# A change to a kernel

A Trainium2 kernel in Tile. Each change is traced through the code before it is run; then its result is given, and at the end why.

## The reference

~~~python
import jax, jax.numpy as jnp
from jax import lax
import numpy as np
D_MODEL = 1024
BATCH = 1
SEQ = 256
DEPTH = 2
N_META = 16
BLOCK = 128
N_PAD = BLOCK - N_META
FOX_HEADS = 8
FOX_HEAD_DIM = D_MODEL // 16
FOX_WIDTH = FOX_HEADS * FOX_HEAD_DIM
GLA_HEADS = 4
GLA_WIDTH = D_MODEL // 2
GLA_DV = GLA_WIDTH // GLA_HEADS
GLA_DK = GLA_DV // 2
GLA_KWIDTH = GLA_HEADS * GLA_DK
GLA_GATE_RANK = 16
GLA_GATE_TEMP = 16.0
D_FF = ((8 * D_MODEL // 3 + 127) // 128) * 128
RMS_EPS = 1e-6
SPLIT_SIZES = (FOX_WIDTH, FOX_WIDTH, FOX_WIDTH, FOX_HEADS, GLA_KWIDTH, GLA_KWIDTH, GLA_WIDTH, GLA_GATE_RANK, GLA_WIDTH, D_MODEL, D_MODEL)
N_IN = 3 * FOX_WIDTH + FOX_HEADS + 2 * GLA_KWIDTH + 2 * GLA_WIDTH + GLA_GATE_RANK + 2 * D_MODEL
kernel_name = "hybrid_fox_gla_macaron_meta"
def rmsnorm(x, gain):
    xf = x.astype(jnp.float32)
    y = xf * lax.rsqrt(jnp.mean(xf * xf, axis=-1, keepdims=True) + RMS_EPS)
    return (y * gain.astype(jnp.float32)).astype(x.dtype)
def swiglu(h, w_gu, w_down):
    gate, up = jnp.split(h @ w_gu, 2, axis=-1)
    return (jax.nn.silu(gate) * up) @ w_down
def to_heads(t, n_heads):
    b, l, _ = t.shape
    return t.reshape(b, l, n_heads, -1).transpose(0, 2, 1, 3)
def from_heads(t):
    b, h, l, d = t.shape
    return t.transpose(0, 2, 1, 3).reshape(b, l, h * d)
def fox_attention(q, k, v, log_f, key_valid):
    lp = q.shape[2]
    cum = jnp.cumsum(log_f, axis=-1)
    scale = FOX_HEAD_DIM ** -0.5
    outs = []
    for start in range(0, lp, BLOCK):
        end = start + BLOCK
        s = jnp.einsum('bhqd,bhkd->bhqk', q[:, :, start:end], k[:, :, :end]).astype(jnp.float32) * scale
        s = s + cum[:, :, start:end, None] - cum[:, :, None, :end]
        qpos = jnp.arange(start, end)[:, None]
        kpos = jnp.arange(end)[None, :]
        allowed = (kpos <= qpos) & (key_valid[None, :end] | (kpos == qpos))
        p = jax.nn.softmax(jnp.where(allowed, s, -jnp.inf), axis=-1)
        outs.append(jnp.einsum('bhqk,bhkd->bhqd', p.astype(v.dtype), v[:, :, :end]))
    return jnp.concatenate(outs, axis=2)
def gla_chunked(q, k, v, log_a):
    b, h, lp, dk = q.shape
    dv = v.shape[-1]
    n = lp // BLOCK
    def to_chunks(t):
        return jnp.moveaxis(t.reshape(b, h, n, BLOCK, t.shape[-1]), 2, 0)
    causal = jnp.tril(jnp.ones((BLOCK, BLOCK), dtype=bool))[:, :, None]
    def step(state, inp):
        qi, ki, vi, ai = inp
        cb = jnp.cumsum(ai, axis=2)
        qf, kf, vf = qi.astype(jnp.float32), ki.astype(jnp.float32), vi.astype(jnp.float32)
        inter = jnp.einsum('bhtk,bhkv->bhtv', qf * jnp.exp(cb), state)
        diff = cb[:, :, :, None, :] - cb[:, :, None, :, :]
        decay = jnp.exp(jnp.where(causal, diff, -jnp.inf))
        att = jnp.einsum('bhtk,bhsk,bhtsk->bhts', qf, kf, decay)
        intra = jnp.einsum('bhts,bhsv->bhtv', att, vf)
        last = cb[:, :, -1:, :]
        new_state = jnp.exp(last[:, :, 0, :, None]) * state + jnp.einsum('bhsk,bhsv->bhkv', kf * jnp.exp(last - cb), vf)
        return new_state, (inter + intra).astype(vi.dtype)
    s0 = jnp.zeros((b, h, dk, dv), jnp.float32)
    _, o = lax.scan(step, s0, (to_chunks(q), to_chunks(k), to_chunks(v), to_chunks(log_a)))
    return jnp.moveaxis(o, 0, 2).reshape(b, h, lp, dv)
def token_mixer(h, key_valid, w_in, w_alpha_up, b_alpha, b_f, g_gla_out, w_fox_o, w_gla_o, w_out):
    valid = key_valid.astype(jnp.float32)[None, :, None]
    points = np.cumsum(SPLIT_SIZES)[:-1].tolist()
    fq, fk, fv, ff, gq, gk, gv, ga, gr, g_merge_a, g_merge_b = jnp.split(h @ w_in, points, axis=-1)
    log_f = jax.nn.log_sigmoid(ff.astype(jnp.float32) + b_f.astype(jnp.float32)) * valid
    o_fox = fox_attention(to_heads(fq, FOX_HEADS), to_heads(fk, FOX_HEADS), to_heads(fv, FOX_HEADS),
                          log_f.transpose(0, 2, 1), key_valid)
    log_a = jax.nn.log_sigmoid((ga @ w_alpha_up).astype(jnp.float32) + b_alpha.astype(jnp.float32)) * (valid / GLA_GATE_TEMP)
    gk = gk * valid.astype(gk.dtype)
    o_gla = gla_chunked(to_heads(gq * (GLA_DK ** -0.5), GLA_HEADS), to_heads(gk, GLA_HEADS),
                        to_heads(gv, GLA_HEADS), to_heads(log_a, GLA_HEADS))
    o_gla = rmsnorm(o_gla, g_gla_out.reshape(GLA_HEADS, 1, GLA_DV))
    o_gla = from_heads(o_gla) * jax.nn.silu(gr)
    y = jax.nn.sigmoid(g_merge_a) * (from_heads(o_fox) @ w_fox_o) + jax.nn.sigmoid(g_merge_b) * (o_gla @ w_gla_o)
    return y @ w_out
def setup_inputs(seed: int = 0) -> dict:
    key = jax.random.key(seed)
    ks = jax.random.split(key, 21)
    def nrm(k, shape, scale):
        return jax.random.normal(k, shape, jnp.float32) * scale
    def gain(k):
        return 1.0 + nrm(k, (DEPTH, D_MODEL), 0.02)
    return {
        "x": nrm(ks[0], (BATCH, SEQ, D_MODEL), 1.0),
        "meta_tokens": nrm(ks[1], (N_META, D_MODEL), 1.0),
        "w_in": nrm(ks[2], (DEPTH, D_MODEL, N_IN), D_MODEL ** -0.5),
        "w_alpha_up": nrm(ks[3], (DEPTH, GLA_GATE_RANK, GLA_KWIDTH), GLA_GATE_RANK ** -0.5),
        "b_alpha": nrm(ks[4], (DEPTH, GLA_KWIDTH), 0.1),
        "b_f": 2.0 + nrm(ks[5], (DEPTH, FOX_HEADS), 0.1),
        "g_gla_out": 1.0 + nrm(ks[6], (DEPTH, GLA_WIDTH), 0.02),
        "w_fox_o": nrm(ks[7], (DEPTH, FOX_WIDTH, D_MODEL), FOX_WIDTH ** -0.5),
        "w_gla_o": nrm(ks[8], (DEPTH, GLA_WIDTH, D_MODEL), GLA_WIDTH ** -0.5),
        "w_out": nrm(ks[9], (DEPTH, D_MODEL, D_MODEL), D_MODEL ** -0.5),
        "w_ffn1_gu": nrm(ks[10], (DEPTH, D_MODEL, 2 * D_FF), D_MODEL ** -0.5),
        "w_ffn1_down": nrm(ks[11], (DEPTH, D_FF, D_MODEL), D_FF ** -0.5),
        "w_ffn2_gu": nrm(ks[12], (DEPTH, D_MODEL, 2 * D_FF), D_MODEL ** -0.5),
        "w_ffn2_down": nrm(ks[13], (DEPTH, D_FF, D_MODEL), D_FF ** -0.5),
        "g_pre_ffn1": gain(ks[14]),
        "g_post_ffn1": gain(ks[15]),
        "g_pre_mix": gain(ks[16]),
        "g_post_mix": gain(ks[17]),
        "g_pre_ffn2": gain(ks[18]),
        "g_post_ffn2": gain(ks[19]),
    }
def reference(x, meta_tokens, w_in, w_alpha_up, b_alpha, b_f, g_gla_out, w_fox_o, w_gla_o, w_out,
              w_ffn1_gu, w_ffn1_down, w_ffn2_gu, w_ffn2_down,
              g_pre_ffn1, g_post_ffn1, g_pre_mix, g_post_mix, g_pre_ffn2, g_post_ffn2):
    b = x.shape[0]
    pad = jnp.zeros((b, N_PAD, D_MODEL), x.dtype)
    meta = jnp.broadcast_to(meta_tokens.astype(x.dtype)[None], (b, N_META, D_MODEL))
    h = jnp.concatenate([pad, meta, x], axis=1)
    key_valid = jnp.arange(h.shape[1]) >= N_PAD
    for l in range(DEPTH):
        h = h + 0.5 * rmsnorm(swiglu(rmsnorm(h, g_pre_ffn1[l]), w_ffn1_gu[l], w_ffn1_down[l]), g_post_ffn1[l])
        mix = token_mixer(rmsnorm(h, g_pre_mix[l]), key_valid, w_in[l], w_alpha_up[l], b_alpha[l], b_f[l],
                          g_gla_out[l], w_fox_o[l], w_gla_o[l], w_out[l])
        h = h + rmsnorm(mix, g_post_mix[l])
        h = h + 0.5 * rmsnorm(swiglu(rmsnorm(h, g_pre_ffn2[l]), w_ffn2_gu[l], w_ffn2_down[l]), g_post_ffn2[l])
    return h[:, BLOCK:]
_drawn_inputs = setup_inputs
def setup_inputs(seed=0):
    import zlib
    import numpy as np
    out = dict(_drawn_inputs(seed))
    spreads = {}
    factors = {'g_gla_out': 3.001, 'g_pre_ffn2': 3.949, 'g_post_ffn2': 5.633, 'b_f': 25.488}
    for name, (base, spread) in spreads.items():
        noise = np.random.default_rng([zlib.crc32(name.encode()), seed]).standard_normal(out[name].shape)
        drawn = base * np.exp(spread * noise) if base else spread * noise
        out[name] = __import__('jax').numpy.asarray(drawn.astype(out[name].dtype))
    for name, factor in factors.items():
        out[name] = (out[name] * factor).astype(out[name].dtype)
    return out
~~~

## The kernel

This version passes the check below. Parts that the changes do not touch are left out, as marked.

~~~python
from contextlib import ExitStack
import numpy as np
import concourse.bass as bass
import concourse.tile as tile
from concourse import mybir
from concourse._compat import with_exitstack
F32 = mybir.dt.float32
F32R = mybir.dt.float32r
I32 = mybir.dt.int32
AF = mybir.ActivationFunctionType
ALU = mybir.AluOpType
AX = mybir.AxisListType
P = 128
META = 16
SEQ = 256
NT = META + SEQ
D = 1024
KC = D // P
FH, FD = 8, 64
GH, GDK, GDV = 4, 64, 128
EPS = 1e-6
NEG = -1e30
LEVELS = (64, 32, 16, 8, 4, 2, 1)
WT, WS = 1024, 512
W_BUFS, S_BUFS = 4, 10
V_PRE1, V_POST1, V_PREM, V_POSTM, V_PRE2, V_POST2 = 0, 8, 16, 24, 32, 40
V_GLA, V_BA, V_BF, NV = 48, 52, 54, 55
C_ID, C_ONE, C_MASK, C_LVL = 0, 128, 130, 402
C_SEL = C_LVL + 128 * (len(LEVELS) + 1)
C_NH = C_SEL + 8
NC = C_NH + 4
B_SM, B_GK, B_GQ, B_FK, B_FQ, B_FV, B_GV, B_GR, B_MA, B_MB, NB_IN = 0, 1, 3, 5, 9, 13, 17, 21, 25, 33, 41
TILES = ((0, 16), (16, 128), (144, 128))
@with_exitstack
def hybrid_kernel(ctx: ExitStack, tc: tile.TileContext, xT, w_in, w_al, w_fg, w_o, w_gu1, w_dn1, w_gu2, w_dn2, vecs, consts, out):
    nc = tc.nc
    depth = w_in.shape[0]
    NJ = w_gu1.shape[1] // 2
    cp = ctx.enter_context(tc.tile_pool(name="cp", bufs=1))
    wp = ctx.enter_context(tc.tile_pool(name="wp", bufs=4))
    sp = ctx.enter_context(tc.tile_pool(name="sp", bufs=2))
    ps = ctx.enter_context(tc.tile_pool(name="ps", bufs=2, space=bass.MemoryType.PSUM))
    BANKS = {"mm": 2, "pp": 2, "s": 3, "po": 1}
    def bank(tag):
        return ps.tile([P, 512], F32, tag=tag, name=tag, bufs=BANKS[tag])
    vec = cp.tile([P, depth, NV], F32, name="vec")
    nc.sync.dma_start(vec, vecs)
    h = cp.tile([P, KC, NT], F32, name="h")
    con = cp.tile([P, NC], F32, name="con")
    ident = con[:, C_ID : C_ID + P]
    one = con[:, C_ONE : C_ONE + 1]
    cmask = con[:, C_MASK : C_MASK + NT]
    nhalf = con[:, C_NH : C_NH + 4]
    ones = cp.tile([P, P], F32, name="ones")
    nc.gpsimd.memset(ones, 1.0)
    def follows(later, earlier, why):
        tc.add_manual_dep(later.ins, earlier.ins.name,
                          mybir.DependencyInfo(mybir.DependencyClass.NoSync, mybir.DependencyReason.DATA), reason=why)
    loaded = []
    def fetch(src, n=WT):
        w = wp.tile([P, WT], F32, tag="w", name="w", bufs=W_BUFS)
        nc.sync.dma_start(w[:, :n], src)
        return w
    def load_w(src, n=WT):
        return loaded.pop(0) if loaded else fetch(src, n)
    for i in range(4):
        nc.sync.dma_start(h[:, 2 * i : 2 * i + 2, :], xT[:, 2 * i : 2 * i + 2, :])
        loaded.append(fetch(w_gu1[0, i]))
    nc.scalar.dma_start(con, consts)
    held = []
    def split(w, a, b):
        n = b - a
        wh = wp.tile([P, WS], F32R, tag="wh", name="wh", bufs=S_BUFS)
        wl = wp.tile([P, WS], F32R, tag="wl", name="wl", bufs=S_BUFS)
        i = nc.scalar.copy(wh[:, :n], w[:, a:b])
        if held:
            held[1] += 1
            if held[1] >= S_BUFS:
                follows(i, held[0], "the operands of the products under way come first")
                held.clear()
        nc.vector.tensor_tensor(wl[:, :n], w[:, a:b], wh[:, :n].bitcast(F32), ALU.subtract)
        return wh, wl
    def mm3(o, w, col, x, start, stop):
        a, b = w[0][:, col : col + P], w[1][:, col : col + P]
        nc.tensor.matmul(o, a, x[0], start=start, stop=False)
        nc.tensor.matmul(o, a, x[1], start=False, stop=False)
        nc.tensor.matmul(o, b, x[0], start=False, stop=stop)
    def run(items, nk):
        def go(w, n):
            at = 0
            for a in range(0, n, WS):
                b = min(n, a + WS)
                s = split(w, a, b)
                for col in range(0, b - a, P):
                    o, x, k = items[at]
                    mm3(o, s, col, x, k == 0, k == nk - 1)
                    at += 1
        return go
    def block(src, o, xh, xl, c0):
        run([(o, (xh[:, c, c0:], xl[:, c, c0:]), c) for c in range(KC)], KC)(load_w(src), WT)
    def group(srcs, outs, xh, xl, c0):
        for i, src in enumerate(srcs):
            items = [(o, (xh[:, c, c0:], xl[:, c, c0:]), c) for c in (2 * i, 2 * i + 1) for o in outs]
            run(items, KC)(load_w(src), WT)
    def inv_rms(parts, n, factor):
        J = -(-n // P)
        while n % J:
            J += 1
        m = n // J
        st = bank("po")
        for i, part in enumerate(parts):
            for j in range(J):
                nc.tensor.matmul(st[:m, j : j + 1], part[:, j * m : (j + 1) * m], one, start=i == 0 and j == 0,
                                 stop=i == len(parts) - 1, skip_group_check=True)
        r = sp.tile([P, 4], F32, tag="r", name="r")
        rp = sp.tile([P, 4], F32, tag="rp", name="rp")
        dg = sp.tile([P, NT], F32, tag="dg", name="dg", bufs=1)
        q = 1.0 / (factor * factor)
        nc.vector.tensor_scalar(r[:m, :J], st[:m, :J], q / D, q * EPS, ALU.mult, ALU.add)
        nc.gpsimd.tensor_tensor(rp[:m, :J], r[:m, :J], nhalf[:m, :J], ALU.pow)
        d = dg[:m, :n].rearrange("p (j t) -> p j t", j=J)
        nc.vector.tensor_tensor(d, ident[:m, :m].unsqueeze(1).broadcast_to([m, J, m]),
                                rp[:m, :J].unsqueeze(2).broadcast_to([m, J, m]), ALU.mult)
        bc = bank("po")
        nc.tensor.matmul(bc[:, :n], ones[:m, :], dg[:m, :n], start=True, stop=True)
        return bc[:, :n]
    def prep(l, gcol, c0, yg=None, rb=None):
        n = NT - c0
        xh = cp.tile([P, KC, NT], F32R, tag="xh", name="xh")
        xl = cp.tile([P, KC, NT], F32R, tag="xl", name="xl")
        for c in range(KC):
            hc = h[:, c, c0:]
            if yg is not None:
                t = sp.tile([P, NT], F32, tag="t", name="t")
# ... lines 135 to 142 left out
        for c in range(KC):
            sq = sp.tile([P, NT], F32, tag="sq", name="sq", bufs=3)
# ... lines 145 to 149 left out
        rs = sp.tile([P, NT], F32, tag="rs", name="rs", bufs=1)
        nc.scalar.copy(rs[:, c0:], bc)
        return xh, xl, rs
    class Post:
        def __init__(self, l, gcol, n):
            self.l, self.g, self.n = l, gcol, n
            self.yg = cp.tile([P, KC, NT], F32, tag="yg", name="yg")
            self.acc = None
        def gain(self, m, o):
            nc.vector.tensor_scalar(self.yg[:, m, : self.n], o, vec[:, self.l, self.g + m : self.g + m + 1], None, ALU.mult)
        def add(self, m, o):
            n = self.n
            sq = sp.tile([P, NT], F32, tag="sq", name="sq", bufs=3)
            nc.scalar.activation(sq[:, :n], o, AF.Square)
            if m == KC - 1:
                self.parts, self.last = [self.acc, sq], o
                return
            self.gain(m, o)
            if m:
                nc.vector.tensor_tensor(sq[:, :n], self.acc[:, :n], sq[:, :n], ALU.add)
            self.acc = sq
        def done(self, factor):
            rb = inv_rms(self.parts, self.n, factor)
            self.gain(KC - 1, self.last)
            return self.yg, rb
    PAIRS = (("mm", "mm"), ("pp", "pp"), ("s", "s"))
    def ffn(l, w_gu, w_dn, xh, xl, rs, gcol, c0):
        n = NT - c0
        with tc.tile_pool(name="ffn", bufs=2) as fp:
            hh = fp.tile([P, NJ, NT], F32R, tag="hh", name="hh", bufs=1)
            hl = fp.tile([P, NJ, NT], F32R, tag="hl", name="hl", bufs=1)
            def act(j, pg, pu):
                tg = fp.tile([P, NT], F32, tag="tg", name="tg")
                nc.vector.tensor_tensor(tg[:, :n], pg, rs[:, c0:], ALU.mult)
                sg = fp.tile([P, NT], F32, tag="sg", name="sg")
                nc.scalar.activation(sg[:, :n], tg[:, :n], AF.Silu)
                tu = fp.tile([P, NT], F32, tag="tu", name="tu")
                nc.vector.tensor_tensor(tu[:, :n], pu, rs[:, c0:], ALU.mult)
                hd = fp.tile([P, NT], F32, tag="hd", name="hd")
                nc.vector.tensor_tensor(hd[:, :n], sg[:, :n], tu[:, :n], ALU.mult)
                nc.scalar.copy(hh[:, j, :n], hd[:, :n])
                nc.vector.tensor_tensor(hl[:, j, :n], hd[:, :n], hh[:, j, :n].bitcast(F32), ALU.subtract)
            o4 = [bank(t)[:, :n] for t in ("mm", "mm", "pp", "pp")]
            group([w_gu[l, i] for i in range(4)], o4, xh, xl, c0)
            act(0, o4[0], o4[2])
            act(1, o4[1], o4[3])
            for j in range(2, NJ):
                o2 = [bank(t)[:, :n] for t in PAIRS[j % 3]]
                for i in range(2):
                    block(w_gu[l, 2 * j + i], o2[i], xh, xl, c0)
                act(j, *o2)
            post = Post(l, gcol, n)
            for m in range(KC):
                o = bank("mm" if m % 2 else "pp")[:, :n]
                for k0 in range(0, NJ, 8):
                    k1 = min(NJ, k0 + 8)
                    w = load_w(w_dn[l, m, :, k0 * P : k1 * P], (k1 - k0) * P)
                    run([(o, (hh[:, k, :n], hl[:, k, :n]), k) for k in range(k0, k1)], NJ)(w, (k1 - k0) * P)
                post.add(m, o)
            return post.done(0.5)
    qa = cp.tile([104, FH, NT], F32, name="qa")
    ka = cp.tile([104, FH, NT], F32, name="ka")
    att = cp.tile([P, 2, 4, P], F32, name="att")
    att0 = cp.tile([META, 2, 2, META], F32, name="att0")
    nc.gpsimd.memset(qa[64:104], 0.0)
    nc.gpsimd.memset(ka[64:104], 0.0)
    nc.gpsimd.memset(att, 0.0)
    nc.gpsimd.memset(att0, 0.0)
    def head_marks():
        nc.scalar.copy(qa[64:72], con[64:72, C_SEL : C_SEL + 8].unsqueeze(2).broadcast_to([8, FH, NT]))
        nc.scalar.copy(ka[96:104], con[96:104, C_SEL : C_SEL + 8].unsqueeze(2).broadcast_to([8, FH, NT]))
    def mixer(l, xh, xl, rs, c0):
        n = NT - c0
        exps, late = [], []
        def act_exp(o, i, **k):
            exps.append(nc.scalar.activation(o, i, AF.Exp, **k))
        with tc.tile_pool(name="mix", bufs=1) as mp, tc.tile_pool(name="tmp", bufs=2) as tp:
            wal = mp.tile([16, GH * GDK], F32, name="wal")
            nc.sync.dma_start(wal, w_al[l])
            def scratch(shape, name):
                t = tp.tile([P, 832], F32, tag="p", name=name)
                k = int(np.prod(shape))
                t = t[:, :k]
                return t.rearrange("p (a b) -> p a b", a=shape[0]) if len(shape) == 2 else t
            first = ["s", "s", "s"]
            def block_of(b, c):
                o = bank(first.pop() if first else "mm")[:, : NT - c]
                block(w_in[l, b], o, xh, xl, c)
                return o
            o4 = [bank(t)[:, :NT] for t in ("mm", "mm", "pp", "pp")]
            group([w_in[l, i] for i in range(4)], o4, xh, xl, 0)
            sm = mp.tile([40, NT], F32, name="sm")
            gk = mp.tile([P, 2, NT], F32, name="gk")
            gq = mp.tile([P, 2, NT], F32, name="gq")
            G = mp.tile([P, 2, NT], F32, name="G")
            nc.vector.tensor_tensor(sm[0:16], o4[0][0:16], rs[0:16], ALU.mult)
            nc.vector.tensor_tensor(sm[32:40], o4[0][32:40], rs[32:40], ALU.mult)
            nc.vector.tensor_tensor(gk[:, 0, :], o4[1], rs, ALU.mult)
            nc.vector.tensor_tensor(gk[:, 1, :], o4[2], rs, ALU.mult)
            nc.vector.scalar_tensor_tensor(gq[:, 0, :], o4[3], GDK**-0.5, rs, ALU.mult, ALU.mult)
            def decays():
                a, b = scratch((3, NT), "lsa"), scratch((3, NT), "lsb")
                zs = [(sm[32:40], slice(32, 40), 2, V_BF)]
                for f in range(2):
                    z = bank("po")[:, :NT]
                    nc.tensor.matmul(z, wal[:, f * P : (f + 1) * P], sm[0:16], start=True, stop=True)
                    zs.append((z, slice(0, P), f, V_BA + f))
                for z, rows, f, col in zs:
                    bias = vec[rows, l, col : col + 1]
                    nc.scalar.activation(a[rows, f, :], z, AF.Abs, bias=bias)
                    nc.vector.tensor_scalar(b[rows, f, :], z, bias, 0.0, ALU.add, ALU.min)
                parts = ((slice(32, 40), 2, 3), (slice(0, P), 0, 2))
                for rows, f0, f1 in parts:
                    nc.scalar.activation(a[rows, f0:f1, :], a[rows, f0:f1, :], AF.Exp, scale=-1.0)
                for rows, f0, f1 in parts:
                    nc.scalar.activation(a[rows, f0:f1, :], a[rows, f0:f1, :], AF.Ln, bias=1.0)
                for rows, f0, f1 in parts:
                    nc.vector.tensor_tensor(b[rows, f0:f1, :], b[rows, f0:f1, :], a[rows, f0:f1, :], ALU.subtract)
                cf = a[32:40, 2, :]
                nc.vector.tensor_tensor_scan(cf, one[32:40].broadcast_to([8, NT]), b[32:40, 2, :], 0.0, ALU.mult, ALU.add)
                for f in range(2):
                    nc.vector.tensor_tensor_scan(G[:, f, :], one.broadcast_to([P, NT]), b[:, f, :], 0.0, ALU.mult, ALU.add)
                if l == 0:
                    head_marks()
                rep = cf.unsqueeze(1).broadcast_to([8, FH, NT])
                nc.scalar.copy(qa[96:104], rep)
                nc.scalar.activation(ka[64:72], rep, AF.Copy, scale=-1.0)
            def gq1():
                o = block_of(B_GQ + 1, 0)
                nc.vector.scalar_tensor_tensor(gq[:, 1, :], o, GDK**-0.5, rs, ALU.mult, ALU.mult)
            def heads(dst, b, i, scale):
                o = block_of(b, 0)
                for j in range(2):
                    s = slice(64 * j, 64 * j + 64)
                    if scale is None:
                        nc.vector.tensor_tensor(dst[0:64, 2 * i + j, :], o[s], rs[s], ALU.mult)
                    else:
                        nc.vector.scalar_tensor_tensor(dst[0:64, 2 * i + j, :], o[s], scale, rs[s], ALU.mult, ALU.mult)
            fv = [mp.tile([P, 512], F32, name=f"fv{i}") for i in range(2)]
            fvm = mp.tile([2 * META, 4, P], F32, name="fvm")
            vm = mp.tile([P, 2 * META], F32, name="vm")
            nc.gpsimd.memset(vm, 0.0)
            gv = [mp.tile([m, 512], F32, name=f"gv{i}") for i, (_, m) in enumerate(TILES)]
            vts = {}
            def values(b, i):
                o = block_of(b, 0)
                vt = tp.tile([P, NT], F32, tag="vt", name="vt")
                nc.vector.tensor_tensor(vt, o, rs, ALU.mult)
                vts[b] = vt
            def turn_fox(i):
                vt = vts.pop(B_FV + i)
                for j in range(2):
                    s = slice(64 * j, 64 * j + 64)
                    nc.scalar.copy(vm[s, META * j : META * (j + 1)], vt[s, 0:META])
                t = bank("s")
                for k in range(2):
                    nc.tensor.transpose(t[:, k * P : (k + 1) * P], vt[:, 16 + k * P : 16 + (k + 1) * P], ident)
                nc.tensor.transpose(t[: 2 * META, 2 * P : 3 * P], vm, ident)
                for k in range(2):
                    nc.scalar.copy(fv[k][:, i * P : (i + 1) * P], t[:, k * P : (k + 1) * P])
                nc.scalar.copy(fvm[:, i, :], t[: 2 * META, 2 * P : 3 * P])
            def turn_gla(i):
                vt = vts.pop(B_GV + i)
                t = bank("s")
                for k, (o, m) in enumerate(TILES):
                    nc.tensor.transpose(t[:m, k * P : (k + 1) * P], vt[:, o : o + m], ident)
                for k, (o, m) in enumerate(TILES):
                    nc.scalar.copy(gv[k][:, i * P : (i + 1) * P], t[:m, k * P : (k + 1) * P])
            gr = mp.tile([P, 4, NT], F32, name="gr")
            ag = cp.tile([P, KC, NT], F32, tag="yg", name="ag")
            bg = mp.tile([P, KC, NT], F32, name="bg")
            def sigmoid(o, i):
                late.append(nc.scalar.activation(o, i, AF.Sigmoid))
            def gate(dst, b, i):
                o = block_of(b, c0)
                nc.vector.tensor_tensor(dst[:, i, :n], o, rs[:, c0:], ALU.mult)
                if dst is gr:
                    sg = tp.tile([P, NT], F32, tag="sg", name="sg")
                    sigmoid(sg[:, :n], gr[:, i, :n])
                    nc.vector.scalar_tensor_tensor(gr[:, i, :n], gr[:, i, :n], vec[:, l, V_GLA + i : V_GLA + i + 1],
                                                   sg[:, :n], ALU.mult, ALU.mult)
                else:
                    sigmoid(dst[:, i, :n], dst[:, i, :n])
            def head_rows(x, hd):
                return x[64 * (hd % 2) : 64 * (hd % 2) + 64, hd // 2]
            def second(x, L):
                return x.rearrange("p (b u l) -> p b u l", u=2, l=L)[:, :, 1, :]
            Es = {}
            def level(i):
                L = LEVELS[i]
                o = 0 if 2 * L <= META else META
                E = tp.tile([P, 2, NT], F32, tag="E", name="E")
                Es[i] = E
                def halves(x):
                    if o == 0:
                        v = x.rearrange("p f (b u l) -> p (f b) u l", u=2, l=L)
                        return v[:, :, 0, :], v[:, :, 1, :]
                    v = x[:, :, o:].rearrange("p f (b u l) -> p f b u l", u=2, l=L)
                    return v[:, :, :, 0, :], v[:, :, :, 1, :]
# ... lines 349 to 356 left out
            def products(i):
                L = LEVELS[i]
                E = Es.pop(i)
# ... lines 360 to 373 left out
                for r in range(2):
                    for o, m, w, nq, c in ((att, P, P, 4, 0), (att0, META, META, 2, 256)):
# ... lines 376 to 381 left out
                        nc.vector.copy_predicated(dst, msk, src)
            def diagonal():
                pp = [bank("pp") for r in range(2)]
                p0 = [bank("s") for r in range(2)] if not c0 else None
# ... lines 386 to 402 left out
            am = mp.tile([META, 2, 4, P], F32, name="am")
            abc = mp.tile([P, 2, 2, P], F32, name="abc")
            ex = None
            def between_decays():
                nonlocal ex
                ex = scratch((2, 416), "ex")
# ... lines 409 to 417 left out
                nc.vector.tensor_tensor(ex[:, :, 272:416], ex[:, :, 272:416], gk[:, :, 0:144], ALU.mult)
            def between():
                pm, pb = [bank("pp") for r in range(2)], [bank("s") for r in range(2)]
                for hd in range(GH):
# ... lines 422 to 431 left out
            ofh = mp.tile([P, 4, NT], F32R, name="ofh")
            ofl = mp.tile([P, 4, NT], F32R, name="ofl")
            soft, turned = {}, {}
            SEGS = ((16, 144, 0), (144, 272, 144))
            def scores(b):
                p = scratch((2, 416), "p")
                mn = tp.tile([P, 4], F32, tag="mn", name="mn")
                s4 = tp.tile([P, 4], F32, tag="s4", name="s4")
# ... lines 440 to 454 left out
                pk = tp.tile([P, 2, 2, META], F32, tag="pk", name="pk")
                nc.scalar.copy(pk, p[:, :, 0:288].rearrange("p r (k x) -> p k r x", k=2)[:, :, :, :META])
                soft[b] = p, pk
            def turn_scores(b):
                p, pk = soft.pop(b)
                pt = tp.tile([P, 2, 384], F32, tag="pt", name="pt")
                ptm = tp.tile([2 * META, SEQ], F32, tag="ptm", name="ptm")
# ... lines 462 to 472 left out
            def weigh(b):
                pt, ptm = turned.pop(b)
                o = bank("po")
                nc.tensor.matmul(o[:, :SEQ], fvm[:, b, :], ptm, start=True, stop=False)
                for r in range(2):
                    s = slice(64 * r, 64 * r + 64)
                    v = slice(b * P + 64 * r, b * P + 64 * r + 64)
                    nc.tensor.matmul(o[s, :SEQ], fv[0][:, v], pt[:, r, 0:256], start=False, stop=False)
                    nc.tensor.matmul(o[s, P:SEQ], fv[1][:, v], pt[:, r, 256:384], start=False, stop=True)
                d = slice(META - c0, n)
                nc.scalar.copy(ofh[:, b, d], o[:, :SEQ])
                nc.vector.tensor_tensor(ofl[:, b, d], o[:, :SEQ], ofh[:, b, d].bitcast(F32), ALU.subtract)
            pm = mp.tile([META, FH, META], F32, name="pm")
            def meta_scores():
# ... lines 487 to 491 left out
                mx = tp.tile([META, FH], F32, tag="mmx", name="mmx")
                sums = tp.tile([META, FH], F32, tag="msm", name="msm")
                def every(x):
                    return x.unsqueeze(2).broadcast_to([META, FH, META])
# ... lines 496 to 501 left out
            def meta_weigh():
                t = bank("s")
                for b in range(4):
                    nc.tensor.transpose(t[: 2 * META, b * META : (b + 1) * META], pm[:, 2 * b : 2 * b + 2, :].rearrange("p a b -> p (a b)"), ident[:META, :META])
                pmT = tp.tile([2 * META, 4 * META], F32, tag="pmT", name="pmT", bufs=1)
                nc.scalar.copy(pmT, t[: 2 * META, : 4 * META])
                o = bank("s")
                for b in range(4):
                    nc.tensor.matmul(o[:, b * META : (b + 1) * META], fvm[:, b, :], pmT[:, b * META : (b + 1) * META], start=True, stop=True)
                o = o[:, : 4 * META].rearrange("p (b q) -> p b q", b=4)
                nc.scalar.copy(ofh[:, :, :META], o)
                nc.vector.tensor_tensor(ofl[:, :, :META], o, ofh[:, :, :META].bitcast(F32), ALU.subtract)
            ogh = mp.tile([P, 4, NT], F32R, name="ogh")
            ogl = mp.tile([P, 4, NT], F32R, name="ogl")
            normed = {}
            def heads_view(t):
                return t.rearrange("p a b -> p (a b)")[:, : GH * P].rearrange("p (h t) -> p h t", h=GH)
            def gla_values(k):
# ... lines 520 to 528 left out
                ss = tp.tile([P, 4], F32, tag="ss", name="ss")
                for hd in range(GH):
                    jk = tp.tile([P, P], F32, tag="jk", name="jk")
                    nc.scalar.activation(jk[:m], o[:, hd, :], AF.Square, accum_out=ss[:m, hd : hd + 1])
                nc.vector.tensor_scalar(ss[:m], ss[:m], 1.0 / GDV, EPS, ALU.mult, ALU.add)
                nc.gpsimd.tensor_tensor(ss[:m], ss[:m], nhalf[:m], ALU.pow)
                on = heads_view(tp.tile([P, 2, NT], F32, tag="E", name="on"))
                nc.vector.tensor_tensor(on[:m], o, ss[:m].unsqueeze(2).broadcast_to([m, GH, P]), ALU.mult)
                normed[k] = on
            def gla_gate(k):
                o, m = TILES[k]
                on = normed.pop(k)
                t = bank("s").rearrange("p (h t) -> p h t", h=GH)[:, :, :m]
                for hd in range(GH):
                    nc.tensor.transpose(t[:, hd, :], on[:m, hd, :], ident[:m, :m])
                og = heads_view(tp.tile([P, 2, NT], F32, tag="E", name="og"))
                d = slice(o - c0, o - c0 + m)
                nc.vector.tensor_tensor(og[:, :, :m], t, gr[:, :, d], ALU.mult)
                nc.scalar.copy(ogh[:, :, d], og[:, :, :m])
                nc.vector.tensor_tensor(ogl[:, :, d], og[:, :, :m], ogh[:, :, d].bitcast(F32), ALU.subtract)
            proj = [(gq1,)]
            for i in range(4):
                proj += [(heads, ka, B_FK + i, i, None), (heads, qa, B_FQ + i, i, FD**-0.5), (values, B_FV + i, i)]
            proj += [(values, B_GV + i, i) for i in range(4)]
            proj += [(gate, gr, B_GR + i, i) for i in range(4)]
            for i in range(KC):
                proj += [(gate, ag, B_MA + i, i), (gate, bg, B_MB + i, i)]
            extra = {}
            def at(i, f, *a):
                extra.setdefault(i, []).append((f, *a))
            at(1, decays)
            for b in range(4):
                at(5 + 3 * b, turn_fox, b)
                at(5 + 3 * b, scores, b)
                at(6 + 3 * b, turn_scores, b)
                at(7 + 3 * b, weigh, b)
            for i in range(len(LEVELS)):
                at(4 + 2 * i, level, i)
                at(5 + 2 * i, products, i)
            at(3, diagonal)
            if not c0:
                at(13, meta_scores)
                at(16, meta_weigh)
            at(17, between_decays)
            at(19, between)
            for i in range(4):
                at(15 + i, turn_gla, i)
            ks = (1, 2) if c0 else (0, 1, 2)
            for i, k in enumerate(ks):
                at(21 + 2 * i, gla_values, k)
                at(23 + 2 * i, gla_gate, k)
            for i, (f, *a) in enumerate(proj):
                for g, *b in extra.pop(i, ()):
                    g(*b)
                f(*a)
            assert not extra
            yh = cp.tile([P, KC, NT], F32R, tag="xh", name="yh")
            yl = cp.tile([P, KC, NT], F32R, tag="xl", name="yl")
            for m in range(KC):
                o2 = [bank(t)[:, :n] for t in PAIRS[m % 3]]
                items = [(o, (x[0][:, k, :n], x[1][:, k, :n]), k) for o, x in zip(o2, ((ofh, ofl), (ogh, ogl))) for k in range(4)]
                run(items, 4)(load_w(w_fg[l, m]), WT)
                nc.vector.tensor_tensor(ag[:, m, :n], ag[:, m, :n], o2[0], ALU.mult)
                nc.vector.tensor_tensor(bg[:, m, :n], bg[:, m, :n], o2[1], ALU.mult)
                nc.vector.tensor_tensor(ag[:, m, :n], ag[:, m, :n], bg[:, m, :n], ALU.add)
                nc.scalar.copy(yh[:, m, :n], ag[:, m, :n])
                nc.vector.tensor_tensor(yl[:, m, :n], ag[:, m, :n], yh[:, m, :n].bitcast(F32), ALU.subtract)
            for a in late:
                follows(a, exps[-1], "one change of the activation table")
            post = Post(l, V_POSTM, n)
            for m0, tags in ((0, ("mm", "mm", "pp", "pp")), (4, ("s", "s", "s", "mm"))):
                o4 = [bank(t)[:, :n] for t in tags]
                group([w_o[l, m0 + i] for i in range(4)], o4, yh[:, :, :n], yl[:, :, :n], 0)
                for i, o in enumerate(o4):
                    post.add(m0 + i, o)
            return post.done(1.0)
    yg = rb = None
    for l in range(depth):
        c0 = META if l == depth - 1 else 0
        x = prep(l, V_PRE1, 0, yg, rb)
        yg, rb = ffn(l, w_gu1, w_dn1, *x, V_POST1, 0)
        x = prep(l, V_PREM, 0, yg, rb)
        yg, rb = mixer(l, *x, c0)
        x = prep(l, V_PRE2, c0, yg, rb)
        yg, rb = ffn(l, w_gu2, w_dn2, *x, V_POST2, c0)
    n = SEQ
    for c in range(KC):
        y = yg[:, c, :n]
        nc.vector.tensor_tensor(y, y, rb, ALU.mult)
        eng = nc.gpsimd if c in (1, 4) else nc.vector
        eng.tensor_tensor(y, y, h[:, c, META:], ALU.add)
        q = nc.sync if c % 2 else nc.scalar
        q.dma_start(out[:, c, :], y)
def blocks(w):
    k, m = w.shape
    return np.ascontiguousarray(w.reshape(k // P, P, m // P, P).transpose(2, 1, 0, 3)).reshape(m // P, P, k)
def grouped(b, first):
    g = b[list(first)].reshape(4, P, 4, 2, P).transpose(2, 1, 3, 0, 4).reshape(4, P, WT)
    return np.concatenate([g, np.delete(b, list(first), axis=0)])
def gu_blocks(w):
    b = blocks(w)
    nj = b.shape[0] // 2
    rest = np.stack([b[:nj], b[nj:]], axis=1)[2:].reshape(-1, P, WT)
    return np.concatenate([b[[0, 1, nj, nj + 1]], rest])
def in_blocks(w):
    sizes = (512, 512, 512, 8, 256, 256, 512, 16, 512, 1024, 1024)
    at = np.concatenate([[0], np.cumsum(sizes)])
    fq, fk, fv, ff, gq, gk, gv, ga, gr, ma, mb = (w[:, a:b] for a, b in zip(at[:-1], at[1:]))
    small = np.zeros((w.shape[0], P), w.dtype)
    small[:, 0:16] = ga
    small[:, 32:40] = ff
    return blocks(np.concatenate([small, gk, gq, fk, fq, fv, gv, gr, ma, mb], axis=1))
def constants():
    c = np.zeros((P, NC), np.float32)
    c[:, C_ID : C_ID + P] = np.eye(P)
    c[:, C_ONE : C_ONE + 2] = 1.0
    i, k = np.arange(P)[:, None], np.arange(NT)[None, :]
    c[:, C_MASK : C_MASK + NT] = np.where(k <= 144 + i, 0.0, NEG)
    s, t = np.arange(P)[:, None], np.arange(P)[None, :]
    for n, L in enumerate(LEVELS):
        c[:, C_LVL + n * P : C_LVL + (n + 1) * P] = (s // (2 * L) == t // (2 * L)) & (s % (2 * L) < L) & (t % (2 * L) >= L)
    n = len(LEVELS)
    c[:, C_LVL + n * P : C_LVL + (n + 1) * P] = np.eye(P)
    c[64:72, C_SEL : C_SEL + 8] = np.eye(8)
    c[96:104, C_SEL : C_SEL + 8] = np.eye(8)
    c[:, C_NH : C_NH + 4] = -0.5
    return c
def pack(x, meta_tokens, w_in, w_alpha_up, b_alpha, b_f, g_gla_out, w_fox_o, w_gla_o, w_out, w_ffn1_gu, w_ffn1_down,
         w_ffn2_gu, w_ffn2_down, g_pre_ffn1, g_post_ffn1, g_pre_mix, g_post_mix, g_pre_ffn2, g_post_ffn2):
    depth = w_in.shape[0]
    seq = np.concatenate([meta_tokens, x[0]], axis=0)
    xT = np.ascontiguousarray(seq.reshape(NT, KC, P).transpose(2, 1, 0))
    vecs = np.zeros((P, depth, NV), np.float32)
    for col, g in ((V_PRE1, g_pre_ffn1), (V_POST1, g_post_ffn1), (V_PREM, g_pre_mix), (V_POSTM, g_post_mix),
                   (V_PRE2, g_pre_ffn2), (V_POST2, g_post_ffn2), (V_GLA, g_gla_out), (V_BA, b_alpha)):
        vecs[:, :, col : col + g.shape[1] // P] = g.reshape(depth, -1, P).transpose(2, 0, 1)
    vecs[32:40, :, V_BF] = b_f.T
    def each(f, *ws):
        return np.stack([f(*(w[l] for w in ws)) for l in range(depth)])
    return {
        "xT": xT,
        "w_in": each(lambda w: grouped(in_blocks(w), range(4)), w_in),
        "w_al": np.ascontiguousarray(w_alpha_up),
        "w_fg": each(lambda a, b: np.concatenate([blocks(a), blocks(b)], axis=2), w_fox_o, w_gla_o),
        "w_o": each(lambda w: np.concatenate([grouped(b, range(4)) for b in np.split(blocks(w), 2)]), w_out),
        "w_gu1": each(lambda w: grouped(gu_blocks(w), range(4)), w_ffn1_gu),
        "w_dn1": each(blocks, w_ffn1_down),
        "w_gu2": each(lambda w: grouped(gu_blocks(w), range(4)), w_ffn2_gu),
        "w_dn2": each(blocks, w_ffn2_down),
        "vecs": vecs,
        "consts": constants(),
    }
def kernel(**inputs):
    import concourse.bacc as bacc
    from concourse.bass_utils import run_bass_kernel_spmd
    arrays = pack(**{k: np.asarray(v) for k, v in inputs.items()})
    nc = bacc.Bacc("TRN2", target_bir_lowering=False, num_devices=1)
    args = [nc.dram_tensor(f"in_{k}", a.shape, mybir.dt.from_np(a.dtype), kind="ExternalInput").ap() for k, a in arrays.items()]
    args.append(nc.dram_tensor("out_0", (P, KC, SEQ), F32, kind="ExternalOutput").ap())
    with tile.TileContext(nc) as tc:
        hybrid_kernel(tc, *args)
    r = run_bass_kernel_spmd(nc, [{f"in_{k}": a for k, a in arrays.items()}], core_ids=[0])
    y = r.results[0]["out_0"]
    return np.ascontiguousarray(y.transpose(2, 1, 0)).reshape(1, SEQ, D)
~~~

## The check

Each version is built for the chip and then run in the instruction-level simulator with its race detector on. The run must end, and the outputs must be finite and agree with the reference within bounds. A version can fail by a data race, a semaphore race, a deadlock, NaN or inf, wrong values, a read of memory that it has not written, or a refusal by the build. The simulator fills memory that was never written with NaN and refuses most reads of bytes that still belong to an earlier tile. Tile gives a tile its slot at its first write; tiles of one tag take their slots in the order in which the code first writes them, while other ready work may be reordered; a deadlock over slots is found when the kernel is built. The race detector takes semaphore waits and drains, with what follows from them, as order. Queue order serves between TensorE's matmuls and transposes, except in the row-tile case below; on another engine it does not order a compute instruction's write after an earlier compute instruction's read, whatever the distance. It also counts as data races, when nothing orders them, two engines on one PSUM bank and 32-partition quadrant, reads included; two matmuls from different row tiles of one tiling mode into one bank and quadrant; and two Pool instructions in which different Q7 cores both read or both write the same 16 partitions, the cores being counted from each operand's start partition. A wait on an engine's compute instruction covers its earlier compute instructions. Most reads of SBUF or PSUM bytes last written under another tensor's name are refused, padding included.

## Change 1, to the kernel above

~~~diff
--- before.py
+++ after.py
@@ -23,16 +23,15 @@
 LEVELS = (64, 32, 16, 8, 4, 2, 1)
 WT, WS = 1024, 512
 W_BUFS, S_BUFS = 4, 10
+LEAD = 2
 V_PRE1, V_POST1, V_PREM, V_POSTM, V_PRE2, V_POST2 = 0, 8, 16, 24, 32, 40
 V_GLA, V_BA, V_BF, NV = 48, 52, 54, 55
-C_ID, C_ONE, C_MASK, C_LVL = 0, 128, 130, 402
-C_SEL = C_LVL + 128 * (len(LEVELS) + 1)
-C_NH = C_SEL + 8
-NC = C_NH + 4
+C_ID, C_MASK, C_LVL = 0, 128, 400
+NC = C_LVL + 128 * (len(LEVELS) + 1)
 B_SM, B_GK, B_GQ, B_FK, B_FQ, B_FV, B_GV, B_GR, B_MA, B_MB, NB_IN = 0, 1, 3, 5, 9, 13, 17, 21, 25, 33, 41
 TILES = ((0, 16), (16, 128), (144, 128))
 @with_exitstack
-def hybrid_kernel(ctx: ExitStack, tc: tile.TileContext, xT, w_in, w_al, w_fg, w_o, w_gu1, w_dn1, w_gu2, w_dn2, vecs, consts, out):
+def hybrid_kernel(ctx: ExitStack, tc: tile.TileContext, xT, w_in, w_al, w_fg, w_o, w_gu1, w_dn1, w_gu2, w_dn2, vecs, consts, marks, out):
     nc = tc.nc
     depth = w_in.shape[0]
     NJ = w_gu1.shape[1] // 2
@@ -48,25 +47,28 @@
     h = cp.tile([P, KC, NT], F32, name="h")
     con = cp.tile([P, NC], F32, name="con")
     ident = con[:, C_ID : C_ID + P]
-    one = con[:, C_ONE : C_ONE + 1]
     cmask = con[:, C_MASK : C_MASK + NT]
-    nhalf = con[:, C_NH : C_NH + 4]
     ones = cp.tile([P, P], F32, name="ones")
     nc.gpsimd.memset(ones, 1.0)
+    one = ones[:, 0:1]
+    nhalf = cp.tile([P, 4], F32, name="nhalf")
+    nc.scalar.activation(nhalf, ones[:, 0:4], AF.Copy, scale=-0.5)
     def follows(later, earlier, why):
         tc.add_manual_dep(later.ins, earlier.ins.name,
                           mybir.DependencyInfo(mybir.DependencyClass.NoSync, mybir.DependencyReason.DATA), reason=why)
     loaded = []
-    def fetch(src, n=WT):
+    def fetch(src, n=WT, step=WT):
         w = wp.tile([P, WT], F32, tag="w", name="w", bufs=W_BUFS)
-        nc.sync.dma_start(w[:, :n], src)
+        for a in range(0, n, step):
+            nc.sync.dma_start(w[:, a : min(n, a + step)], src[:, a : min(n, a + step)])
         return w
     def load_w(src, n=WT):
         return loaded.pop(0) if loaded else fetch(src, n)
     for i in range(4):
-        nc.sync.dma_start(h[:, 2 * i : 2 * i + 2, :], xT[:, 2 * i : 2 * i + 2, :])
-        loaded.append(fetch(w_gu1[0, i]))
-    nc.scalar.dma_start(con, consts)
+        for c in (2 * i, 2 * i + 1):
+            nc.sync.dma_start(h[:, c, :], xT[:, c, :])
+        loaded.append(fetch(w_gu1[0, i], step=WT if i else WS))
+    nc.sync.dma_start(con, consts)
     held = []
     def split(w, a, b):
         n = b - a
@@ -80,6 +82,10 @@
                 held.clear()
         nc.vector.tensor_tensor(wl[:, :n], w[:, a:b], wh[:, :n].bitcast(F32), ALU.subtract)
         return wh, wl
+    def split_all(w, n=WT):
+        for a in range(0, n, WS):
+            b = min(n, a + WS)
+            yield split(w, a, b), b - a
     def mm3(o, w, col, x, start, stop):
         a, b = w[0][:, col : col + P], w[1][:, col : col + P]
         nc.tensor.matmul(o, a, x[0], start=start, stop=False)
@@ -88,16 +94,16 @@
     def run(items, nk):
         def go(w, n):
             at = 0
-            for a in range(0, n, WS):
-                b = min(n, a + WS)
-                s = split(w, a, b)
-                for col in range(0, b - a, P):
+            parts = split_all(w, n) if not isinstance(w, list) else w
+            for s, m in parts:
+                for col in range(0, m, P):
                     o, x, k = items[at]
                     mm3(o, s, col, x, k == 0, k == nk - 1)
                     at += 1
         return go
     def block(src, o, xh, xl, c0):
-        run([(o, (xh[:, c, c0:], xl[:, c, c0:]), c) for c in range(KC)], KC)(load_w(src), WT)
+        w = src if isinstance(src, list) else load_w(src)
+        run([(o, (xh[:, c, c0:], xl[:, c, c0:]), c) for c in range(KC)], KC)(w, WT)
     def group(srcs, outs, xh, xl, c0):
         for i, src in enumerate(srcs):
             items = [(o, (xh[:, c, c0:], xl[:, c, c0:]), c) for c in (2 * i, 2 * i + 1) for o in outs]
@@ -215,9 +221,8 @@
     nc.gpsimd.memset(ka[64:104], 0.0)
     nc.gpsimd.memset(att, 0.0)
     nc.gpsimd.memset(att0, 0.0)
-    def head_marks():
-        nc.scalar.copy(qa[64:72], con[64:72, C_SEL : C_SEL + 8].unsqueeze(2).broadcast_to([8, FH, NT]))
-        nc.scalar.copy(ka[96:104], con[96:104, C_SEL : C_SEL + 8].unsqueeze(2).broadcast_to([8, FH, NT]))
+    nc.gpsimd.dma_start(qa[64:72], marks)
+    nc.gpsimd.dma_start(ka[96:104], marks)
     def mixer(l, xh, xl, rs, c0):
         n = NT - c0
         exps, late = [], []
@@ -232,9 +237,10 @@
                 t = t[:, :k]
                 return t.rearrange("p (a b) -> p a b", a=shape[0]) if len(shape) == 2 else t
             first = ["s", "s", "s"]
+            ahead = {}
             def block_of(b, c):
                 o = bank(first.pop() if first else "mm")[:, : NT - c]
-                block(w_in[l, b], o, xh, xl, c)
+                block(ahead.pop(b), o, xh, xl, c)
                 return o
             o4 = [bank(t)[:, :NT] for t in ("mm", "mm", "pp", "pp")]
             group([w_in[l, i] for i in range(4)], o4, xh, xl, 0)
@@ -269,11 +275,10 @@
                 nc.vector.tensor_tensor_scan(cf, one[32:40].broadcast_to([8, NT]), b[32:40, 2, :], 0.0, ALU.mult, ALU.add)
                 for f in range(2):
                     nc.vector.tensor_tensor_scan(G[:, f, :], one.broadcast_to([P, NT]), b[:, f, :], 0.0, ALU.mult, ALU.add)
-                if l == 0:
-                    head_marks()
-                rep = cf.unsqueeze(1).broadcast_to([8, FH, NT])
-                nc.scalar.copy(qa[96:104], rep)
-                nc.scalar.activation(ka[64:72], rep, AF.Copy, scale=-1.0)
+                nf = sm[32:40]
+                nc.vector.tensor_scalar(nf, cf, -1.0, None, ALU.mult)
+                nc.scalar.dma_start(qa[96:104], cf.unsqueeze(1).broadcast_to([8, FH, NT]))
+                nc.scalar.dma_start(ka[64:72], nf.unsqueeze(1).broadcast_to([8, FH, NT]))
             def gq1():
                 o = block_of(B_GQ + 1, 0)
                 nc.vector.scalar_tensor_tensor(gq[:, 1, :], o, GDK**-0.5, rs, ALU.mult, ALU.mult)
@@ -554,6 +559,7 @@
             for i in range(KC):
                 proj += [(gate, ag, B_MA + i, i), (gate, bg, B_MB + i, i)]
             extra = {}
+            order = [next(x for x in (*a, B_GQ + 1) if isinstance(x, int)) for _, *a in proj]
             def at(i, f, *a):
                 extra.setdefault(i, []).append((f, *a))
             at(1, decays)
@@ -563,21 +569,24 @@
                 at(6 + 3 * b, turn_scores, b)
                 at(7 + 3 * b, weigh, b)
             for i in range(len(LEVELS)):
-                at(4 + 2 * i, level, i)
-                at(5 + 2 * i, products, i)
-            at(3, diagonal)
+                at(6 + 2 * i, level, i)
+                at(7 + 2 * i, products, i)
+            at(20, diagonal)
             if not c0:
                 at(13, meta_scores)
                 at(16, meta_weigh)
-            at(17, between_decays)
-            at(19, between)
+            at(19, between_decays)
+            at(21, between)
             for i in range(4):
                 at(15 + i, turn_gla, i)
             ks = (1, 2) if c0 else (0, 1, 2)
             for i, k in enumerate(ks):
-                at(21 + 2 * i, gla_values, k)
-                at(23 + 2 * i, gla_gate, k)
+                at(23 + 2 * i, gla_values, k)
+                at(25 + 2 * i, gla_gate, k)
             for i, (f, *a) in enumerate(proj):
+                while order and len(ahead) < LEAD:
+                    b = order.pop(0)
+                    ahead[b] = list(split_all(load_w(w_in[l, b])))
                 for g, *b in extra.pop(i, ()):
                     g(*b)
                 f(*a)
@@ -596,11 +605,14 @@
             for a in late:
                 follows(a, exps[-1], "one change of the activation table")
             post = Post(l, V_POSTM, n)
-            for m0, tags in ((0, ("mm", "mm", "pp", "pp")), (4, ("s", "s", "s", "mm"))):
-                o4 = [bank(t)[:, :n] for t in tags]
-                group([w_o[l, m0 + i] for i in range(4)], o4, yh[:, :, :n], yl[:, :, :n], 0)
-                for i, o in enumerate(o4):
-                    post.add(m0 + i, o)
+            o4 = [bank(t)[:, :n] for t in ("mm", "mm", "pp", "pp")]
+            group([w_o[l, i] for i in range(4)], o4, yh[:, :, :n], yl[:, :, :n], 0)
+            for m, o in enumerate(o4):
+                post.add(m, o)
+            for m in range(4, KC):
+                o = bank("s")[:, :n]
+                block(w_o[l, m], o, yh[:, :, :n], yl[:, :, :n], 0)
+                post.add(m, o)
             return post.done(1.0)
     yg = rb = None
     for l in range(depth):
@@ -641,7 +653,6 @@
 def constants():
     c = np.zeros((P, NC), np.float32)
     c[:, C_ID : C_ID + P] = np.eye(P)
-    c[:, C_ONE : C_ONE + 2] = 1.0
     i, k = np.arange(P)[:, None], np.arange(NT)[None, :]
     c[:, C_MASK : C_MASK + NT] = np.where(k <= 144 + i, 0.0, NEG)
     s, t = np.arange(P)[:, None], np.arange(P)[None, :]
@@ -649,9 +660,6 @@
         c[:, C_LVL + n * P : C_LVL + (n + 1) * P] = (s // (2 * L) == t // (2 * L)) & (s % (2 * L) < L) & (t % (2 * L) >= L)
     n = len(LEVELS)
     c[:, C_LVL + n * P : C_LVL + (n + 1) * P] = np.eye(P)
-    c[64:72, C_SEL : C_SEL + 8] = np.eye(8)
-    c[96:104, C_SEL : C_SEL + 8] = np.eye(8)
-    c[:, C_NH : C_NH + 4] = -0.5
     return c
 def pack(x, meta_tokens, w_in, w_alpha_up, b_alpha, b_f, g_gla_out, w_fox_o, w_gla_o, w_out, w_ffn1_gu, w_ffn1_down,
          w_ffn2_gu, w_ffn2_down, g_pre_ffn1, g_post_ffn1, g_pre_mix, g_post_mix, g_pre_ffn2, g_post_ffn2):
@@ -670,13 +678,14 @@
         "w_in": each(lambda w: grouped(in_blocks(w), range(4)), w_in),
         "w_al": np.ascontiguousarray(w_alpha_up),
         "w_fg": each(lambda a, b: np.concatenate([blocks(a), blocks(b)], axis=2), w_fox_o, w_gla_o),
-        "w_o": each(lambda w: np.concatenate([grouped(b, range(4)) for b in np.split(blocks(w), 2)]), w_out),
+        "w_o": each(lambda w: grouped(blocks(w), range(4)), w_out),
         "w_gu1": each(lambda w: grouped(gu_blocks(w), range(4)), w_ffn1_gu),
         "w_dn1": each(blocks, w_ffn1_down),
         "w_gu2": each(lambda w: grouped(gu_blocks(w), range(4)), w_ffn2_gu),
         "w_dn2": each(blocks, w_ffn2_down),
         "vecs": vecs,
         "consts": constants(),
+        "marks": np.ascontiguousarray(np.broadcast_to(np.eye(FH, dtype=np.float32)[:, :, None], (FH, FH, NT))),
     }
 def kernel(**inputs):
     import concourse.bacc as bacc
~~~

### Trace

1. The hunks in order.
 - Constants: `LEAD = 2`. The one, selector and -0.5 columns leave `con`; `C_MASK=128`, `C_LVL=400`, `NC=1424`. A DRAM argument `marks` is added.
 - `one` becomes `ones[:, 0:1]`; `nhalf` becomes a new [128,4] tile in `cp`, written by ScalarE.
 - `fetch` gains `step`; `h` loads per chunk; `con` loads on the sync queue.
 - `split_all` is a generator; `run` and `block` also accept a list of finished splits (tags `wh`, `wl`, 10 slots each).
 - `head_marks` goes; two Pool DMAs write `qa[64:72]` and `ka[96:104]`.
 - `block_of` takes its weights from `ahead`.
 - In `decays`, negated sums go to `sm[32:40]`, and two ACT-queue DMAs write `qa[96:104]` and `ka[64:72]`.
 - Levels, products, diagonal, between and the GLA steps move to later indices; the projection loop fills `ahead`.
 - The second half of `w_o` runs as four plain blocks on `s` banks.
 - Host: `w_o` packing, `constants`, `marks`.

2. Constant columns. The mask occupies 128 to 399 (272 columns), the level masks 400 to 1423 (8 x 128). `constants()` writes them through the same names. `con` shrinks from 5752 to 5696 bytes per partition and `nhalf` takes 16, so space does not grow. Padded to 32-byte units this is 5760 against 5696 + 32 = 5728.

3. Who writes `one` and `nhalf`? `nc.gpsimd.memset(ones, 1.0)` fills all of `ones` first. `nc.scalar.activation(nhalf, ones[:, 0:4], AF.Copy, scale=-0.5)` yields -0.5 in all 128 x 4 places. The readers are the Pool `pow` operations on `nhalf[:m, :J]` and `nhalf[:m]`, all inside four columns. `one[32:40].broadcast_to([8, NT])` and `b[32:40, 2, :]` both start at partition 32, so the different-quadrant vector hazard does not arise. The values are those of the old columns.

4. `fetch`. For `w_gu1[0, 0]`, `step=512` gives ranges 0:512 and 512:1024, covering the tile. Every other call has `step=1024` and `n` at most 1024, hence one DMA. The eight `h` DMAs cover chunks 0 to 7 once each. Tile supplies the wait of each reader on its DMA.

5. Does `run` still match items and columns? Without a list, `split_all(w, n)` is lazy: split, four products, split, four products, the old order. With a list of two entries, each `(pair, 512)`, `at` runs 0 to 7. A short last weight with `n` of 640, for instance, gives widths 512 and 128 and five products. Correct.

6. The order of prefetched blocks. For `(gq1,)`, `a` is empty, so `B_GQ + 1 = 4` is found. For `(heads, ka, B_FK + i, i, None)` the tile `ka` is not an int, so the first int is 5 + i. For `(values, B_FV + i, i)` it is 13 + i, and for gates it is the block number. The length is 37, like `proj`.
 - Trip 0: `ahead` gets 4 and 5; `gq1` pops 4.
 - Trip 1: one more, 9, is fetched; `heads` pops 5.
 - Trip 17: block 21 was fetched at trip 16, 22 comes now, and 21 is popped.
 - Trip 36: `order` is empty and the last entry is popped. No KeyError occurs, and `ahead` ends empty.

7. Can `wh` slots deadlock? At most two blocks, four splits, sit ahead of use. The split for block i+1 needs a slot given five blocks earlier, whose products appear earlier in the code and wait on no later split. With 10 slots no cycle forms. The `w` slots are freed by the split readers, which depend only on those same slots. The `held` counter sees splits in the same sequence: eight in the group, then the ninth and tenth. Its setting lies in left-out lines of `prep`, but its instruction precedes the mixer in the code.

8. Marks. `memset` writes `qa[64:104]` and `ka[64:104]`, then the DMAs overwrite `qa[64:72]` and `ka[96:104]` with [8,8,272] from DRAM. `marks[p, h, t]` is 1 where p = h, as the selector copy gave. Nothing later writes those rows, so layer 1 keeps them. DMA on the Pool queue has no cast or transpose here.

9. Cumulative sums by DMA. `sm[32:40]` is read by the `Abs` activation and the `ADD, min` operation. Is it overwritten too early? `nf` is computed from `cf`, which comes through the scan from `b - a`, which needs both readers' results. Tile also tracks the overlap. The matmul reads only `sm[0:16]`.
 The sources have partition dim 8, a zero-step dim of 8, then 272 contiguous; a DMA source may repeat, and the later dim stays in its partition, as the Trainium skill's DMA page asks. The destinations are eight partitions of 8 x 272, each byte once. `qa` rows 96 to 103 get +cf and `ka` rows 64 to 71 get -cf, matching the old copies. `lsa` is released after the DMA read; the next `p` tile that needs its slot is in `scores(0)` at trip 5, and that release waits only on earlier work.

10. The schedule shift. Levels fall at 6, 8, ..., 18 and products at 7, ..., 19, so each `E` is consumed before the next is made. `between_decays` at 19 makes `ex` in tag `p`, after `turn_scores(3)` at 15; `between` at 21 follows. `gla_values` are at 23, 25, 27 and `gla_gate` at 25, 27, 29, all below 37, so `assert not extra` holds. At 25 the gate for the first tile was registered before the second values, as before.

11. Diagonal at 20 instead of 3. Could it wipe the level results in `att`? Its lines 386 to 402 are left out. `att` is cleared once outside the mixer and `products` uses `copy_predicated`; the identity mask stored after the level masks fits a predicated write of only the diagonal, which commutes with the levels. The printed lines show no whole write. It uses two `pp` and at most two `s` banks, within 2 and 3, and `between` takes the next ones at 21.

12. Does the sigmoid rule now close a cycle? `follows(a, exps[-1], ...)` binds every sigmoid to the last recorded exponential. Gates start at trip 17, while `level(6)` is at 18 and `between_decays` at 19. The hidden lines probably make an exponential at 19 the last one, so sigmoids of trips 17 and 18 would wait on an instruction written later.
 A path from those sigmoids back to that exponential is needed for deadlock. Gate outputs leave `mm` by a VectorE multiply into `gr`, before the sigmoid, so banks are free. The `sg` tiles, two slots, are written only by sigmoids and read by the `gr` product, so gates 19 and 20 merely wait. `level(6)`, `products(6)`, `turn_gla` and `ex` take `E`, `pp`, `s` and `p`, none held by a sigmoid. `gr` is first used by `gla_gate` at 25. The edge points forward in the code but the printed graph has no cycle, and scheduling happens at exit of the context, after all edges exist.

13. Output projection. `grouped(blocks(w), range(4))` gives four grouped tiles, then plain blocks 4 to 7 in place. `block(w_o[l, m], ...)` multiplies all eight chunks of `yh`, with `k` 0 starting and 7 stopping. `s` has three banks; the `m = 7` bank is held for `gain(KC - 1, self.last)` and nothing later in `done` needs `s`. The chain of squares is unchanged.

14. Host order: `marks` follows `consts` in the dictionary, and the signature puts `marks` before `out`. They match.

15. Forecast: no fault is established. The riskiest new access is the ACT-queue DMA reading `nf` in reused `sm` rows; the chain through `cf` closes it. What remains open is the forward sigmoid edge and the unseen body of `diagonal`; neither shows a failure in the printed lines. A pass is expected.

Verdict before the run: it passes the check (chance of passing: 75 in 100).

### Result

The version passed the check.

## Why change 1 passed

A near version gave wrong values:

~~~text
output 0 (1, 256, 1024): relative error 9.672e-01 (under 2e-2 is asked for); farthest at (0, 165, 262): -13.30581283569336 for 8.017033576965332
~~~

From that version to this one (the hunks that bear on the fault; 8 others are left out):

~~~diff
--- before.py
+++ after.py
@@ -670,5 +679,5 @@
         "w_al": np.ascontiguousarray(w_alpha_up),
         "w_fg": each(lambda a, b: np.concatenate([blocks(a), blocks(b)], axis=2), w_fox_o, w_gla_o),
-        "w_o": each(lambda w: np.concatenate([grouped(b, range(4)) for b in np.split(blocks(w), 2)]), w_out),
+        "w_o": each(lambda w: grouped(blocks(w), range(4)), w_out),
         "w_gu1": each(lambda w: grouped(gu_blocks(w), range(4)), w_ffn1_gu),
         "w_dn1": each(blocks, w_ffn1_down),
~~~

The place most easily broken is the second half of the output projection. The kernel runs `block(w_o[l, m], ...)` for `m` 4 to 7, and `block` takes tile `m` as the eight input chunks of output block `m`. The line that keeps this right is `grouped(blocks(w), range(4))`: it regroups only blocks 0 to 3, for `group`, and leaves 4 to 7 plain.

The printed hunk leaves that kernel loop alone, and the 8 left out are marked as not bearing on the fault; the near version's host line was `np.concatenate([grouped(b, range(4)) for b in np.split(blocks(w), 2)])`. There tile 4+i holds input chunks 2i and 2i+1 of all four outputs 4 to 7. `block` summed its eight column groups as one output over eight chunks, so four of the eight output blocks were built from the wrong weights.

Shapes are equal, so nothing refuses it. The message shows finite values with relative error 9.672e-01. Its farthest element is feature 262, in block 2, which `w_o` packs correctly. That is consistent with the post norm, the residual `h` and the following FFNs spreading the error to every block. The message names no line; the cause follows from the code: the one printed hunk is this host line, and it alone makes the packing disagree with the loop. In the kernel before the change both halves were grouped and both ran through `group`, which matched.

On a chip. No chip run of this version is shown, and a pass in the simulator leaves that open.

The trace in hindsight. The forecast was right. Step 13 decided it: it matched the four grouped tiles and the plain blocks 4 to 7 to the two loops that read them, though step 15 named another access as riskiest.

Step 5 has one example that does not occur in this kernel, though its arithmetic holds: "A short last weight with n of 640". `D_FF` is 2816, so `NJ` is 22 and the chunks go 8, 8, 6; the short weight is 768 wide, split into 512 and 256, with six products. Its conclusion stands. The other numbers recount.

Steps 11 and 12 rested on left-out lines: `diagonal`'s body and where the last exponential is recorded ("probably"). The pass settles, for the build and simulator, that `diagonal` at 20 keeps `att` right and that the sigmoid edges close no cycle.

To carry over. When a kernel switches some weight tiles from a grouped loop to a plain block loop, check that the host packing regroups exactly the tiles the grouped loop reads, because equal shapes hide a mismatch.
